# A change to a kernel

A Trainium2 kernel in raw Bass. Each change is traced through the code before it is run; then its result is given, and at the end why.

## The inputs

From the reference program:

~~~python
D_MODEL = 1024
BATCH = 1
SEQ = 512
DEPTH = 2
CHUNK = 64
N_EVEN = (DEPTH + 1) // 2
N_ODD = DEPTH // 2
GLA_HEADS = 4
GLA_DK = 64
GLA_DV = 128
GLA_GATE_RANK = 16
GLA_TAU = 16.0
SWA_Q_HEADS = 8
SWA_KV_HEADS = 2
SWA_HEAD_DIM = 64
SWA_WINDOW = 128
SWA_WINDOW_CHUNKS = SWA_WINDOW // CHUNK
ROPE_THETA = 10000.0
GDN_HEADS = 8
GDN_DK = 128
GDN_DV = 128
CONV_K = 4
CONV_CH = 2 * GDN_HEADS * GDN_DK + GDN_HEADS * GDN_DV
D_FF = ((8 * D_MODEL + 3 * 256 - 1) // (3 * 256)) * 256
ALPHA = (2 * DEPTH) ** 0.25
BETA_INIT = (8 * DEPTH) ** -0.25
LN_EPS = 1e-5
RMS_EPS = 1e-6
EVEN_WIDTHS = (GLA_HEADS * GLA_DK, GLA_HEADS * GLA_DK, GLA_HEADS * GLA_DV, GLA_GATE_RANK,
               GLA_HEADS * GLA_DV, SWA_Q_HEADS * SWA_HEAD_DIM, SWA_KV_HEADS * SWA_HEAD_DIM,
               SWA_KV_HEADS * SWA_HEAD_DIM)
EVEN_IN = sum(EVEN_WIDTHS)
EVEN_MIX = GLA_HEADS * GLA_DV + SWA_Q_HEADS * SWA_HEAD_DIM
ODD_WIDTHS = (CONV_CH, GDN_HEADS, GDN_HEADS, GDN_HEADS * GDN_DV)
def setup_inputs(seed: int = 0) -> dict:
    key = jax.random.key(seed)
    ks = jax.random.split(key, 24)
    f32 = jnp.float32
    nrm = lambda kk, shape, scale: jax.random.normal(kk, shape, f32) * scale
    dt0 = jnp.exp(jax.random.uniform(ks[10], (N_ODD, GDN_HEADS), f32, math.log(1e-3), math.log(1e-1)))
    return {
        'x': nrm(ks[0], (BATCH, SEQ, D_MODEL), 1.0),
        'ev_w_in': nrm(ks[1], (N_EVEN, D_MODEL, EVEN_IN), D_MODEL ** -0.5),
        'ev_gla_w_a2': nrm(ks[2], (N_EVEN, GLA_GATE_RANK, GLA_HEADS * GLA_DK), GLA_GATE_RANK ** -0.5),
        'ev_gla_b_a': nrm(ks[3], (N_EVEN, GLA_HEADS * GLA_DK), 0.1),
        'ev_gla_norm_g': 1.0 + nrm(ks[4], (N_EVEN, GLA_HEADS * GLA_DV), 0.02),
        'ev_swa_sinks': nrm(ks[5], (N_EVEN, SWA_Q_HEADS), 1.0),
        'ev_w_out': nrm(ks[6], (N_EVEN, EVEN_MIX, D_MODEL), BETA_INIT * EVEN_MIX ** -0.5),
        'od_w_in': nrm(ks[7], (N_ODD, D_MODEL, ODD_IN), D_MODEL ** -0.5),
        'od_conv_w': nrm(ks[8], (N_ODD, CONV_K, CONV_CH), CONV_K ** -0.5),
        'od_a_log': jnp.log(jax.random.uniform(ks[9], (N_ODD, GDN_HEADS), f32, 1.0, 16.0)),
        'od_dt_bias': dt0 + jnp.log(-jnp.expm1(-dt0)),
        'od_norm_g': 1.0 + nrm(ks[11], (N_ODD, GDN_DV), 0.02),
        'od_w_out': nrm(ks[12], (N_ODD, ODD_MIX, D_MODEL), BETA_INIT * ODD_MIX ** -0.5),
        'ffn_w_gate': nrm(ks[13], (DEPTH, D_MODEL, D_FF), D_MODEL ** -0.5),
        'ffn_w_up': nrm(ks[14], (DEPTH, D_MODEL, D_FF), D_MODEL ** -0.5),
        'ffn_w_down': nrm(ks[15], (DEPTH, D_FF, D_MODEL), BETA_INIT * D_FF ** -0.5),
        'ln1_g': 1.0 + nrm(ks[16], (DEPTH, D_MODEL), 0.02),
        'ln1_b': nrm(ks[17], (DEPTH, D_MODEL), 0.02),
        'ln2_g': 1.0 + nrm(ks[18], (DEPTH, D_MODEL), 0.02),
        'ln2_b': nrm(ks[19], (DEPTH, D_MODEL), 0.02),
    }
def setup_inputs(seed=0):
    import zlib
    import numpy as np
    out = dict(_drawn_inputs(seed))
    spreads = {}
    factors = {'ev_gla_w_a2': 3.332,
     'ev_gla_b_a': 8.0,
     'ev_gla_norm_g': 8.0,
     'ev_swa_sinks': 8.0,
     'od_norm_g': 67.017}
    for name, (base, spread) in spreads.items():
        noise = np.random.default_rng([zlib.crc32(name.encode()), seed]).standard_normal(out[name].shape)
        drawn = base * np.exp(spread * noise) if base else spread * noise
        out[name] = jnp.asarray(drawn.astype(out[name].dtype))
    for name, factor in factors.items():
        out[name] = (out[name] * factor).astype(out[name].dtype)
    return out
~~~

## The kernel

This version passes the check below. Parts that the changes do not touch are left out, as marked.

~~~python
from contextlib import ExitStack
import numpy as np
import concourse.bass as bass
from concourse import mybir
F32 = mybir.dt.float32
F32R = mybir.dt.float32r
I32 = mybir.dt.int32
ALU = mybir.AluOpType
ACT = mybir.ActivationFunctionType
AX = mybir.AxisListType.X
P = 128
D = 1024
SEQ = 512
NT = SEQ // P
KD = D // P
CH = 64
NC = SEQ // CH
DFF = ((8 * D + 3 * 256 - 1) // (3 * 256)) * 256
KF = DFF // P
# ... lines 20 to 22 left out
GH, GDK, GDV, GRANK, TAU = 4, 64, 128, 16, 16.0
QH, KVH, HD = 8, 2, 64
# ... lines 25 to 34 left out
SQ0 = GR0 + GH * GDV
# ... lines 36 to 39 left out
WCOLS = 2048
LEVELS = (1, 2, 4, 8, 16, 32, 64)
QK_AFTER = 2
def shape_constants():
# ... lines 44 to 57 left out
    keep = np.broadcast_to((np.arange(SEQ) % CH != 0).astype(np.float32), (P, SEQ))
    return {
        "c_eye": np.eye(P, dtype=np.float32),
        "c_upto": upto,
        "c_odd": np.ascontiguousarray(np.concatenate([(neg_t == 0.0).astype(np.float32), neg_t, pos_l, levels], 1)),
        "c_rope": np.ascontiguousarray(rope),
        "c_keep": np.ascontiguousarray(keep),
    }
def weight_plan(A):
    blocks = []
    def add(name, w, k0, nk, c0, width):
        view = w[k0 * P:(k0 + nk) * P, c0:c0 + width].rearrange("(k p) n -> p k n", p=P)
        blocks.append((name, k0, nk, width, view))
    def add_tm(name, w, kt, c0, width):
        k0 = 0
        while k0 < kt:
            nk = (kt - k0) % 4 or 4
            add(name, w, k0, nk, c0, width)
            k0 += nk
    ev, od = A["ev_w_in"][0], A["od_w_in"][0]
    def ffn(layer):
        g, u, d = (A[n][layer] for n in ("ffn_w_gate", "ffn_w_up", "ffn_w_down"))
        for f in range(0, KF, 2):
            add(("gate", layer, f), g, 0, KD, f * P, 256)
# ... lines 82 to 89 stand in the diff
    add_tm(("gv",), ev, KD, GV0, 512)
    add_tm(("gr",), ev, KD, GR0, 512)
    for half in range(2):
        add_tm(("mix", 0, half), A["ev_w_out"][0], KD, half * 512, 512)
    ffn(0)
    for part, c0 in ((1, OK0), (0, OQ0), (2, OV0)):
        for n in range(0, KD, 2):
            add(("conv", part * KD + n), od, 0, KD, c0 + n * P, 256)
    for half in range(2):
        add_tm(("og", half), od, KD, OG0 + half * 512, 512)
    for half in range(2):
        add_tm(("mix", 1, half), A["od_w_out"][0], KD, half * 512, 512)
    ffn(1)
    return blocks
# ... lines 104 to 109 left out
FILLED = set(FILLERS.values()) | set(TAIL_FILLERS[0]) | set(TAIL_FILLERS[1])
OG_ORDER = [FILLERS[k] for k in sorted(FILLERS) if FILLERS[k][0] == "og"]
def unit_plan():
    u = []
    tiles = range(NT)
    def ln(i):
        u.extend(("xT", i, k) for k in range(KD))
    def ffn(layer):
        for f in range(0, KF, 2):
# ... lines 119 to 126 stand in the diff
    u += [("a2", 0), ("a2", 1)] + [("gv", t) for t in tiles]
    for t in tiles:
        u += [("score", t, 0), ("score", t, 1), ("kd", t), ("gr", t), ("gattn", t), ("gstate", t, 0), ("gout", t),
# ... lines 130 to 133 left out
    u += [("mix", 0, half, t) for half in range(2) for t in tiles if ("mix", 0, half, t) not in FILLED]
    ln(1)
    ffn(0)
    ln(2)
    for i, n in enumerate(CONV_ORDER):
# ... lines 139 to 147 left out
    for t in tiles:
# ... lines 149 to 164 left out
    u += [("mix", 1, half, t) for half in range(2) for t in tiles if ("mix", 1, half, t) not in FILLED]
    ln(3)
    ffn(1)
    return {key: i for i, key in enumerate(u)}
def trunk_kernel(nc, A, out):
    blocks = weight_plan(A)
    NB = len(blocks)
    unit = unit_plan()
    first_block = {}
    for b, blk in enumerate(blocks):
        first_block.setdefault(blk[0], b)
    ctx = ExitStack()
    with ctx:
        base = (nc.sbuf_base + 63) // 64 * 64
        here = [base]
        def sb(name, shape, dt=F32, at=None):
            size = (int(np.prod(shape[1:])) * 4 + 31) // 32 * 32
            off = here[0] if at is None else at
            if at is None:
                here[0] += size
            assert off + size <= nc.sbuf_usable_end, (name, off + size)
            return nc.alloc_sbuf_tensor_at(name, shape, dt, offset=off)
        w_raw = sb("w_raw", [P, 2, WCOLS])
        w_hi = sb("w_hi", [P, 2, WCOLS], F32R)
# ... lines 189 to 195 stand in the diff
        convw = sb("convw", [P, CONV_K * 3 * KD])
        sinks = sb("sinks", [P, QH])
        a_log = sb("a_log", [P, GDN_H])
# ... lines 199 to 202 left out
        rstd = sb("rstd", [P, NT])
# ... lines 204 to 216 left out
        s_max = sb("s_max", [P, QH])
        s_snk = sb("s_snk", [P, QH])
        s_den = sb("s_den", [P, QH])
        g_mu = sb("g_mu", [P, GH])
        g_var = sb("g_var", [P, GH])
        ARENA = here[0]
        q_pad = sb("q_pad", [P, GH, SEQ])
        g_q = sb("g_q", [P, 2, SEQ])
        g_k = sb("g_k", [P, 2, SEQ])
        g_kd = sb("g_kd", [P, 2, SEQ])
# ... lines 227 to 233 stand in the diff
        g_norm = sb("g_norm", [P, GH * GDV])
        g_at = sb("g_at", [P, GH, P])
        g_kdt = sb("g_kdt", [P, 2, P])
# ... lines 237 to 239 left out
        r_tmp = sb("r_tmp", [P, 4, QH, RH])
        s_v = sb("s_v", [P, NT, KVH * HD])
        s_vsh = sb("s_vsh", [P, NT, KVH * HD])
        s_qT = sb("s_qT", [P, QH // 2, SEQ])
        s_kT = sb("s_kT", [P, 2 * KVH, CH + SEQ])
        q_rot_at = here[0]
        q_rot = sb("q_rot", [P, NT, QH * HD])
        k_pad = sb("k_pad", [P, NT, 2 * KVH, P])
        s_p = sb("s_p", [P, 2, 512], at=q_rot_at)
        s_pT = sb("s_pT", [P, 2, 512], at=q_rot_at + 4096)
        o_tm = sb("o_tm", [P, 2, D], at=q_rot_at + 8192)
        here[0] = ARENA
        h_hi = sb("h_hi", [P, KF, SEQ], F32R)
        h_lo = sb("h_lo", [P, KF, SEQ], F32R)
        ln_rows = sb("ln_rows", [P, 2, D])
        f_ab = sb("f_ab", [P, 4, SEQ])
        rows_at = ARENA + 2 * KF * SEQ * 4
        vec_rows = sb("vec_rows", [P, P], at=rows_at)
        conv_rows = sb("conv_rows", [P, P], at=rows_at + 512)
        here[0] = ARENA
        qkv = sb("qkv", [P, 3 * KD, SEQ])
        gate_s = sb("gate_s", [P, NT, D])
        o_upto = sb("o_upto", [P, P])
# ... lines 263 to 268 left out
        ba_raw = sb("ba_raw", [P, KD, P], at=here[0])
        ba_hi = sb("ba_hi", [P, KD, P], F32R, at=here[0] + KD * P * 4)
        ba_lo = sb("ba_lo", [P, KD, P], F32R, at=here[0] + 2 * KD * P * 4)
        ba_fm = sb("ba_fm", [BA, SEQ], at=here[0])
# ... lines 273 to 279 left out
        OO = sb("OO", [P, GDN_H, P])
        banks = [ctx.enter_context(nc.psum_tensor(f"bank{i}", [P, 512], F32)) for i in range(8)]
        def sem(name):
            return ctx.enter_context(nc.semaphore(name))
# ... lines 284 to 290 stand in the diff
        w_used = sem("w_used")
        consts = sem("consts")
        zeroed = sem("zeroed")
        def bank(key):
            return banks[unit[key] % 8]
        def full(e, key):
            if e is nc.vector or e is nc.scalar:
                e.drain()
            e.wait_ge(bank_full[unit[key] % 8], unit[key] // 8 + 1)
        def taken(e, key):
# ... lines 301 to 309 stand in the diff
        count = 0
        for b, (name, k0, nk, width, _) in enumerate(blocks):
            last = b + 1 == NB or blocks[b + 1][0] != name
# ... lines 313 to 318 left out
            else:
                key = {"skv": ("skv", NT - 1), "sq": ("sq", NT - 1), "gv": ("gv", NT - 1), "gr": ("gr", NT - 1),
                       "gq": ("gq", 1), "gk": ("gk", 1), "ga": ("ga",)}.get(name[0])
# ... lines 322 to 324 left out
                    key = ("conv", name[1] + 1)
                elif key is None:
# ... lines 327 to 333 stand in the diff
            "ba_landed", "ba_hi_ready", "ba_lo_ready", "ba_exp", "ba_mid", "g_ready", "dec_ready", "dec_exp", "conv_raw", "conv_silu",
            "conv_sq", "rn_ready", "gu_ready", "e_ready", "ga_arg", "gt_arg", "ga_exp", "gt_exp", "gate_ready", "eye_ready", "s0_ready", "o_sq",
# ... lines 336 to 350 left out
        tile_cols = [slice(t * P, (t + 1) * P) for t in range(NT)]
        hsl = [slice(0, Q4), slice(Q4, GDN_H)]
        N_CONST, N_CONST_ODD = 15, 4
        @block_.sync
        def _(sp):
# ... lines 356 to 369 stand in the diff
            small.append((vec_rows[64:66, :], A["ev_gla_b_a"].rearrange("l (k p) -> (l k) p", p=P)))
            small.append((conv_rows[0:96, :], A["od_conv_w"][0].rearrange("c (n p) -> (c n) p", p=P)))
            small.append((sinks[:, :], A["ev_swa_sinks"][0:1, :].broadcast_to([P, QH])))
            small.append((a_log[:, :], A["od_a_log"][0:1, :].broadcast_to([P, GDN_H])))
            small.append((dt_bias[:, :], A["od_dt_bias"][0:1, :].broadcast_to([P, GDN_H])))
            small.append((onorm_row[:, :], A["od_norm_g"][0:1, :].broadcast_to([P, P])))
            small.append((g_a2[:, :], A["ev_gla_w_a2"][0]))
            small.append((g_keep[:, :], A["c_keep"]))
            small.append((g_norm[:, :], A["ev_gla_norm_g"][0:1, :].broadcast_to([P, GH * GDV])))
            small.append((rope[:, :, :, :], A["c_rope"].rearrange("p (t c r) -> p t c r", t=NT, c=2)))
            for dst, src in small:
                sp.dma_start(dst, src).then_inc(consts, 16)
            assert len(small) == N_CONST
            def load_until(b):
                while at[0] < b:
                    load_block(at[0])
                    at[0] += 1
            def load_ln(i):
                g, v = (("ln1_g", "ln1_b"), ("ln2_g", "ln2_b"))[(i + 1) % 2]
                layer = (i - 1) // 2
                for j, nm in enumerate((g, v)):
# ... lines 391 to 396 stand in the diff
            load_until(first_block[("down", 0, 1)])
            sp.wait_ge(s["x_affine"], 2 * NT)
            load_ln(2)
            load_until(first_block[("gate", 1, 0)] + 1)
            taken(sp, ("oT", 1, NT - 1, 1))
            load_ln(3)
            load_until(first_block[("down", 1, 1)])
            sp.wait_ge(s["x_affine"], 6 * NT)
            load_ln(4)
            load_until(NB)
            for t in range(NT):
                sp.wait_ge(y_ready[t], 2)
                sp.dma_start(out[0, t * P:(t + 1) * P, :], x_tm[:, t, :]).then_inc(s["out_sent"], 16)
            sp.wait_ge(s["out_sent"], 16 * NT)
# ... lines 411 to 420 stand in the diff
                for k in range(1, KD, 2):
# ... lines 422 to 432 stand in the diff
            affine, turned = {}, {}
            for i, name in ((1, ("gate", 0, 0)), (2, ("conv", KD)), (3, ("gate", 1, 0))):
# ... lines 435 to 465 left out
            def delta_rule():
# ... lines 467 to 469 left out
                for t in range(NT):
                    for hg in range(2):
                        taken(pool, ("drow", t, hg))
                        pool.tensor_tensor(GT[:, hsl[hg], :], GU[:, hsl[hg], :],
                                           o_negt[:, :].unsqueeze(1).broadcast_to([P, 4, P]), ALU.add)\
# ... lines 475 to 485 left out
                    for name in (("og", 1), ("mix", 1, 0)):
                        if t == SPLIT_IN[name]:
                            split_lo(first_block[name])
                            split_lo(first_block[name] + 1)
# ... lines 490 to 496 stand in the diff
                if b == first_block[("gr",)] + 1:
                    for t in range(NT):
# ... lines 499 to 501 left out
                if b in turned:
                    low_parts(turned[b])
                    if turned[b] == 2:
                        pool.wait_ge(s["ba_hi_ready"], 1)
                        pool.tensor_tensor(ba_lo[:, :, :], ba_raw[:, :, :], ba_hi[:, :, :].bitcast(F32), ALU.subtract)\
                            .then_inc(s["ba_lo_ready"], 1)
                if b in affine:
                    i, t = affine[b]
                    n = 2 * (NT * (i - 1) + t)
                    full(pool, ("xT", i, KD - 1))
                    pool.wait_ge(s["ln_landed"], 32 * i)
                    pool.tensor_tensor(x_tm[:, t, :], x_tm[:, t, :], ln_rows[:, 0, :], ALU.mult)\
                        .then_inc(s["x_affine"], 1)
                    pool.wait_ge(s["x_affine"], n + 1)
                    pool.tensor_tensor(x_tm[:, t, :], x_tm[:, t, :], ln_rows[:, 1, :], ALU.add)\
# ... lines 517 to 519 left out
            pool.wait_ge(s["ln_landed"], 32 * 4)
            for t in range(NT // 2):
                pool.wait_ge(s["z_norm"], NT * 3 + t + 1)
                pool.tensor_tensor(x_tm[:, t, :], x_tm[:, t, :], ln_rows[:, 0, :], ALU.mult).then_inc(y_ready[t], 1)
                pool.wait_ge(y_ready[t], 1)
                pool.tensor_tensor(x_tm[:, t, :], x_tm[:, t, :], ln_rows[:, 1, :], ALU.add).then_inc(y_ready[t], 1)
        @block_.scalar
        def _(act):
            steps = [0]
            split = [0]
            def link(ins):
                steps[0] += 1
                ins.then_inc(s["act_step"], 1)
                act.wait_ge(s["act_step"], steps[0])
# ... lines 534 to 551 stand in the diff
                for t in range(NT):
                    act.wait_ge(s["ln_var"], NT * (i - 1) + t + 1)
                    act.activation(rstd[:, t:t + 1], mv[:, t, 1:2], ACT.Sqrt, bias=eps[:, 0:1])\
                       .then_inc(s["ln_stat"], 1)
            def round_o(layer, t):
                for i in range(2):
                    full(act, ("oT", layer, t, i))
                    act.activation(x_hi[:, 4 * i:4 * i + 4, tile_cols[t]], fm4(("oT", layer, t, i)),
                                   ACT.Copy).then_inc(s["o_hi_ready"], 1)
            def ffn(layer):
                for f in range(0, KF, 2):
                    b = first_block[("gate", layer, f)]
                    split_to(b + 1)
                    for j in range(2):
# ... lines 566 to 568 left out
                        take(act.activation(f_ab[:, j, :], bank(("gate", layer, f + j))[:, :], ACT.Silu),
                             ("gate", layer, f + j))
                    split_to(b + 2)
                    for j in range(2):
                        taken(act, ("up", layer, f + j))
                        act.activation(h_hi[:, f + j, :], f_ab[:, 2 + j, :], ACT.Copy).then_inc(s["h_hi_ready"], 1)
# ... lines 575 to 588 stand in the diff
            split_to(first_block[("gk",)])
            for n in range(2):
                full(act, ("gq", n))
                take(act.activation(g_q[:, n, :], bank(("gq", n))[:, :], ACT.Copy, scale=GDK ** -0.5), ("gq", n))
            split_to(first_block[("ga",)])
            for n in range(2):
                full(act, ("gk", n))
                take(act.activation(g_k[:, n, :], bank(("gk", n))[:, :], ACT.Copy), ("gk", n))
            split_to(first_block[("gv",)])
            full(act, ("ga",))
            take(act.activation(g_ga[:, :], bank(("ga",))[0:GRANK, :], ACT.Copy), ("ga",))
            split_to(first_block[("gv",)] + 1)
            for t in range(NT):
                full(act, ("qT", t))
                take(act.activation(s_qT[:, :, tile_cols[t]], fm4(("qT", t)), ACT.Copy), ("qT", t))
                full(act, ("kT", t))
                take(act.activation(s_kT[:, :, CH + t * P:CH + (t + 1) * P], fm4(("kT", t)), ACT.Copy), ("kT", t))
            act.wait_ge(s["a2_mid"], 2)
            link(act.activation(g_e[:, :, :], g_kd[:, :, :], ACT.Exp))
# ... lines 608 to 654 left out
            for dst, c0, n in ((o_upto, 0, P), (o_negt, P, P), (o_posl, 2 * P, P)):
                act.dma_start(dst[:, :], A["c_odd"][:, c0:c0 + n]).then_inc(consts, 16)
# ... lines 657 to 660 left out
            act.activation(ba_hi[:, :, :], ba_raw[:, :, :], ACT.Copy).then_inc(s["ba_hi_ready"], 1)
# ... lines 662 to 749 left out
            split_to(NB - 1)
            layer_norm(4)
        @block_.vector
        def _(dve):
            steps = [0]
            def link(ins):
                steps[0] += 1
                ins.then_inc(s["dve_step"], 1)
                dve.wait_ge(s["dve_step"], steps[0])
            def k4(key):
                return bank(key)[:, :].rearrange("p (k n) -> p k n", k=4)
# ... lines 761 to 764 left out
            def round_x(i):
                gcol = 32 * ((i + 1) % 2) + 8 * ((i - 1) // 2)
                def low(k):
                    dve.wait_ge(s["x_hi_ready"], KD * i + k + 1)
                    dve.tensor_tensor(x_lo[:, k, :], f_ab[:, k % 4, :], x_hi[:, k, :].bitcast(F32), ALU.subtract)\
                       .then_inc(s[("x_lo_even", "x_lo_odd")[k % 2]], 1)
                for k in range(KD):
                    full(dve, ("xT", i, k))
# ... lines 773 to 787 stand in the diff
                    cols = x_hi[:, 4 * i:4 * i + 4, tile_cols[t]].bitcast(F32)
                    take(dve.tensor_tensor(x_lo[:, 4 * i:4 * i + 4, tile_cols[t]], k4(("oT", layer, t, i)), cols,
                                           ALU.subtract), ("oT", layer, t, i))
            def layer_norm(i, group, layer):
                def normalise(t):
                    dve.wait_ge(s["ln_stat"], NT * (i - 1) + t + 1)
                    link(dve.reciprocal(rstd[:, t:t + 1], rstd[:, t:t + 1]))
                    if i == 4 and t >= NT // 2:
                        dve.wait_ge(s["ln_landed"], 32 * 4)
                        dve.scalar_tensor_tensor(x_tm[:, t, :], x_tm[:, t, :], mv[:, t, 0:1], ln_rows[:, 0, :],
                                                 ALU.subtract, ALU.mult).then_inc(y_ready[t], 1)
                        dve.wait_ge(y_ready[t], 1)
                        dve.scalar_tensor_tensor(x_tm[:, t, :], x_tm[:, t, :], rstd[:, t:t + 1], ln_rows[:, 1, :],
                                                 ALU.mult, ALU.add).then_inc(y_ready[t], 1)
                        return
                    dve.tensor_scalar(x_tm[:, t, :], x_tm[:, t, :], mv[:, t, 0:1], rstd[:, t:t + 1],
                                      ALU.subtract, ALU.mult).then_inc(s["z_norm"], 1)
                for half in range(2):
                    for t in range(NT):
                        if (group, layer, half, t) not in FILLED:
                            add_sublayer(i, group, layer, half, t)
                        if half:
                            dve.wait_ge(s["half_stats"], 2 * NT * (i - 1) + NT + t + 1)
                            dve.bn_aggr(mv[:, t, :], stats[:, t, :, :].rearrange("p a b -> p (a b)"))\
                               .then_inc(s["ln_var"], 1)
                            if t:
                                normalise(t - 1)
                normalise(NT - 1)
            def add_sublayer(i, group, layer, half, t):
# ... lines 817 to 822 stand in the diff
                taken(dve, key)
                dve.bn_stats(stats[:, t, half, :], cols).then_inc(s["half_stats"], 1)
            def ffn(layer):
                for f in range(KF):
                    n = layer * KF + f
                    taken(dve, ("gate", layer, f))
                    full(dve, ("up", layer, f))
                    take(dve.tensor_tensor(f_ab[:, 2 + f % 2, :], bank(("up", layer, f))[:, :], f_ab[:, f % 2, :],
                                           ALU.mult), ("up", layer, f))
# ... lines 832 to 840 stand in the diff
            def rotate(src, dst, t, heads):
                cos = over_heads(rope[:, t, 0, :], heads)
                sin = over_heads(rope[:, t, 1, :], heads)
                a, b, c, d = (r_tmp[:, i, 0:heads, :] for i in range(4))
                dve.tensor_tensor(a, src[:, :, 0:RH], cos, ALU.mult)
                dve.tensor_tensor(b, src[:, :, RH:HD], sin, ALU.mult)
                dve.tensor_tensor(c, src[:, :, RH:HD], cos, ALU.mult)
                link(dve.tensor_tensor(d, src[:, :, 0:RH], sin, ALU.mult))
# ... lines 849 to 854 stand in the diff
                last = rotate(src, even[:, :, 0, 0:HD], t, KVH)
                take(last, ("skv", t))
                taken(dve, ("skv", t))
                dve.tensor_copy(even[:, :, 1, HD:P], even[:, :, 0, 0:HD]).then_inc(s["k_rotated"], 1)
# ... lines 859 to 868 stand in the diff
                     ("a2", n))
                taken(dve, ("a2", n))
# ... lines 871 to 873 left out
            link(dve.scalar_tensor_tensor(g_kd[:, :, :], g_B[:, :, :], 0.0, g_e[:, :, :], ALU.min, ALU.subtract))
            for n in range(2):
                dve.tensor_tensor_scan(g_B[:, n, :], g_keep[:, :], g_kd[:, n, :], 0.0, ALU.mult, ALU.add)\
# ... lines 877 to 879 left out
            for n in range(2):
                bv = g_B[:, n, :].rearrange("p (c l) -> p c l", l=CH)
                ins = dve.tensor_tensor(s_p[:, n, :].rearrange("p (c l) -> p c l", l=CH),
                                        bv[:, :, CH - 1:CH].broadcast_to([P, NC, CH]), bv, ALU.subtract)
            ins.then_inc(s["g_gate"], 1)
            dve.wait_ge(s["g_exp"], 1)
            taken(dve, ("gq", 1))
            for e in range(2):
                rows = slice(e * GDK, (e + 1) * GDK)
# ... lines 889 to 897 left out
            for t in range(NT):
# ... lines 899 to 940 left out
                sq = r_tmp[:, 0:2, :, :].rearrange("p a b c -> p (a b c)")
                link(dve.tensor_tensor(sq, o_tm[:, t % 2, 0:512], o_tm[:, t % 2, 0:512], ALU.mult))
                dve.tensor_reduce(g_var[:, :], heads4(sq), AX, ALU.add).then_inc(s["o_var"], 1)
# ... lines 944 to 967 left out
            for i, n in enumerate(CONV_ORDER):
# ... lines 969 to 971 left out
                for back in range(1, CONV_K):
                    tap = (CONV_K - 1 - back) * 3 * KD + n
                    dst = conv_acc(i)[:, back:]
# ... lines 975 to 1019 left out
            def out_square_sum(t):
                for hg in range(2):
                    dve.wait_ge(s["o_sq"], 2 * t + hg + 1)
                    dve.tensor_reduce(oms[:, hsl[hg]], M1[:, hsl[hg], :], AX, ALU.add).then_inc(s["ov_ready"], 1)
# ... lines 1024 to 1028 left out
            for t in range(NT):
# ... lines 1030 to 1118 left out
                for hg in H if t < NT - 1 else ():
                    key = ("kv", t, hg)
                    full(dve, key)
                    for h in range(4 * hg, 4 * hg + 4):
                        ins = dve.scalar_tensor_tensor(ST[:, h, :], ST[:, h, :], edl[:, h:h + 1],
                                                       k4(key)[:, h % 4, :], ALU.mult, ALU.add)
# ... lines 1125 to 1132 left out
            round_x(3)
# ... lines 1134 to 1136 left out
        def _(pe):
            def fill(key):
# ... lines 1139 to 1141 left out
                return bank(key)
            def done(ins, key):
                ins.then_inc(bank_full[unit[key] % 8], 1)
            def mm3(out_ap, st, mv_, start, stop):
                pe.matmul(out_ap, st[0], mv_[0], start=start, stop=False)
# ... lines 1147 to 1155 stand in the diff
                return tuple(w[:, b % 2, at_:at_ + width] for w in (w_hi, w_lo))
            def xcols(k, cols):
                return x_hi[:, k, cols], x_lo[:, k, cols]
            def hcols(k, cols):
                return h_hi[:, k, cols], h_lo[:, k, cols]
            ALL = slice(0, SEQ)
            def fm_block(b, keys, fresh=None, width=P):
# ... lines 1163 to 1165 left out
                for n, k in steps:
                    if n == 0:
                        weights_there(b, k)
                    if fresh is not None and n == 0:
                        low_part_there(pe, fresh, k)
                    ps = fill(keys[n]) if k == 0 else bank(keys[n])
# ... lines 1172 to 1174 left out
            def tm_group(name, wait_k, src=xcols, kt=KD, in_turn=False, tiles=range(NT)):
                b = first_block[name]
                while b < NB and blocks[b][0] == name:
                    _, k0, nk, width, _v = blocks[b]
                    steps = [(kk, t) for kk in range(nk) for t in tiles]
                    if in_turn and k0 + nk == kt:
                        steps = [(kk, t) for t in tiles for kk in range(nk)]
                    waited = -1
                    for kk, t in steps:
                        if kk > waited:
                            weights_there(b, kk)
                            wait_k(k0 + kk)
                            waited = kk
                        key = (*name, t)
                        ps = fill(key) if k0 + kk == 0 else bank(key)
                        ins = mm3(ps[:, 0:width], src(k0 + kk, tile_cols[t]), weights(b, kk, 0, width),
                                  k0 + kk == 0, k0 + kk == kt - 1)
                        if k0 + kk == kt - 1:
                            done(ins, key)
                    if k0 + nk < kt:
                        ins.then_inc(w_used, 1)
                    b += 1
            def no_wait(k):
# ... lines 1198 to 1208 left out
                done(ins, key)
            def filler(t, place):
                if (t, place) in FILLERS:
# ... lines 1212 to 1221 stand in the diff
                        if t == NT - 1:
                            done(ins, ("xT", i, k))
            def turn_o(layer, t):
                for i in range(2):
# ... lines 1226 to 1231 left out
                    for j in range(4):
                        k = 4 * i + j
                        src = o_tm[:, t % 2, k * P:(k + 1) * P] if layer == 0 else OO[:, k, :]
                        ins = pe.transpose(ps[:, j * P:(j + 1) * P], src, eye[:, :])
                    done(ins, ("oT", layer, t, i))
            def mix_and_norm(layer):
                def have(k):
                    taken(pe, ("oT", layer, NT - 1, k // 4))
                for half in range(2):
                    tiles = [t for t in range(NT) if ("mix", layer, half, t) not in FILLED]
                    tm_group(("mix", layer, half), have, in_turn=half == 1, tiles=tiles)
                turn_x(2 * layer + 1)
            def ffn(layer):
                for f in range(0, KF, 2):
                    fresh = 2 * layer + 1 if f == 0 else None
                    b = first_block[("gate", layer, f)]
                    fm_block(b, [("gate", layer, f), ("gate", layer, f + 1)], fresh)
                    fm_block(b + 1, [("up", layer, f), ("up", layer, f + 1)])
                def have(k):
# ... lines 1251 to 1264 stand in the diff
            for t in range(NT):
                ps = fill(("qT", t))
                taken(pe, ("sq", t))
                for j in range(4):
                    ins = pe.transpose(ps[:, j * P:(j + 1) * P], q_rot[:, t, j * P:(j + 1) * P], eye[:, :])
# ... lines 1270 to 1272 left out
                for j in range(4):
                    ins = pe.transpose(ps[:, j * P:(j + 1) * P], k_pad[:, t, j, :], eye[:, :])
# ... lines 1275 to 1279 left out
            tm_group(("gv",), no_wait)
# ... lines 1281 to 1405 left out
            for t in range(NT):
# ... lines 1407 to 1479 left out
                for hg in H:
                    taken(pe, ("ws", t, hg))
                    taken(pe, ("qk", t, hg))
                    ps = bank(("o", t, hg))
# ... lines 1484 to 1499 left out
def kernel(**inputs):
    import concourse.bacc as bacc
    from concourse.bass_utils import run_bass_kernel_spmd
    nc = bacc.Bacc("TRN2", target_bir_lowering=False, num_devices=1)
# ... lines 1504 to 1509 stand in the diff
    out = nc.dram_tensor("out_dram", (1, SEQ, D), F32, kind="ExternalOutput").ap()
    trunk_kernel(nc, views, out)
    r = run_bass_kernel_spmd(nc, [arrays], core_ids=[0])
    return r.results[0]["out_dram"]
~~~

## The check

Each version is built for the chip and then run in the instruction-level simulator with its race detector on. The run must end, and the outputs must be finite and agree with the reference within bounds. A version can fail by a data race, a semaphore race, a deadlock, NaN or inf, wrong values, a read of memory that it has not written, or a refusal by the build. The simulator fills memory that was never written with NaN and refuses most reads of bytes that still belong to an earlier tile.

## Change 1, to the kernel above

~~~diff
--- before.py
+++ after.py
@@ -82,8 +82,8 @@
             add(("up", layer, f), u, 0, KD, f * P, 256)
         for half in range(2):
             add_tm(("down", layer, half), d, KF, half * 512, 512)
+    add_tm(("sq",), ev, KD, SQ0, 512)
     add(("skv",), ev, 0, KD, SKV0, 2 * KVH * HD)
-    add_tm(("sq",), ev, KD, SQ0, 512)
     add(("gq",), ev, 0, KD, GQ0, 256)
     add(("gk",), ev, 0, KD, GK0, 256)
     add(("ga",), ev, 0, KD, GA0, P)
@@ -119,8 +119,7 @@
             u.extend([("gate", layer, f), ("gate", layer, f + 1), ("up", layer, f), ("up", layer, f + 1)])
         for half in range(2):
             u.extend(("down", layer, half, t) for t in tiles)
-    ln(0)
-    u += [("skv", t) for t in tiles] + [("const", 0), ("const", 1)] + [("sq", t) for t in tiles]
+    u += [("sq", t) for t in tiles] + [("skv", t) for t in tiles] + [("const", 0), ("const", 1)]
     u += [("gq", 0), ("gq", 1), ("gk", 0), ("gk", 1), ("ga",)]
     for t in tiles:
         u += [("qT", t), ("kT", t)]
@@ -189,7 +188,9 @@
         w_lo = sb("w_lo", [P, 2, WCOLS], F32R)
         x_hi = sb("x_hi", [P, KD, SEQ], F32R)
         x_lo = sb("x_lo", [P, KD, SEQ], F32R)
+        x_at = here[0]
         x_tm = sb("x_tm", [P, NT, D])
+        x_fm = sb("x_fm", [P, KD, SEQ], at=x_at)
         eye = sb("eye", [P, P])
         small0 = here[0]
         lnc = sb("lnc", [P, 66])
@@ -227,7 +228,9 @@
         g_B = sb("g_B", [P, 2, SEQ])
         g_e = sb("g_e", [P, 2, SEQ])
         g_v = sb("g_v", [P, NT, GH * GDV])
+        g_r_at = here[0]
         g_r = sb("g_r", [P, NT, GH * GDV])
+        warm = sb("warm", [P, SEQ], F32R, at=g_r_at)
         g_ga = sb("g_ga", [GRANK, SEQ])
         g_a2 = sb("g_a2", [GRANK, GH * GDK])
         g_keep = sb("g_keep", [P, SEQ])
@@ -284,7 +287,8 @@
         bank_full = [sem(f"bank_full{i}") for i in range(8)]
         bank_taken = [sem(f"bank_taken{i}") for i in range(8)]
         w_landed = [sem(f"w_landed{i}") for i in range(2)]
-        x_landed = [sem(f"x_landed{t}") for t in range(NT)]
+        x_fm_landed = [sem(f"x_fm_landed{k}") for k in range(KD)]
+        w_first = [sem(f"w_first{k}") for k in range(4)]
         y_ready = [sem(f"y_ready{t}") for t in range(NT)]
         w_hi_ready = sem("w_hi_ready")
         w_lo_ready = sem("w_lo_ready")
@@ -301,9 +305,14 @@
             e.wait_ge(bank_taken[unit[key] % 8], unit[key] // 8 + 1)
         def take(ins, key):
             ins.then_inc(bank_taken[unit[key] % 8], 1)
-        def half_cols(b, half):
+        def pieces(b):
             _, _, nk, width, _v = blocks[b]
-            return slice(0, nk // 2 * width) if half == 0 else slice(nk // 2 * width, nk * width)
+            n = nk if b == 0 else 2
+            return [slice(i * nk // n * width, (i + 1) * nk // n * width) for i in range(n)]
+        def split_count(b, i):
+            return i + 1 if b == 0 else 2 * b + 2 + i + 1
+        def split_all(b):
+            return split_count(b, len(pieces(b)) - 1)
         def low_part_there(e, i, k):
             e.wait_ge(s[("x_lo_even", "x_lo_odd")[k % 2]], KD // 2 * i + k // 2 + 1)
         block_end = []
@@ -327,7 +336,7 @@
                     key = (*name, NT - 1)
                 block_end.append((bank_full[unit[key] % 8], unit[key] // 8 + 1))
         s = {n: sem(n) for n in (
-            "eye_landed", "ln_landed", "x_hi_ready", "x_lo_even", "x_lo_odd", "z_norm", "half_stats", "ln_stat", "ln_var",
+            "eye_landed", "x_landed", "ln_landed", "warm_ready", "x_hi_ready", "x_lo_even", "x_lo_odd", "z_norm", "half_stats", "ln_stat", "ln_var",
             "x_affine", "out_sent", "act_step", "dve_step", "o_hi_ready", "h_hi_ready", "h_lo_ready",
             "sv_copied", "sv_shifted", "k_rotated", "a2_exp", "a2_mid", "g_scan", "g_exp", "g_gate",
             "k_decayed", "q_gated", "k_gated", "s_shift", "s_prob", "o_var", "o_rstd", "o_even", "gr_ready",
@@ -356,14 +365,14 @@
             def load_block(b):
                 name, k0, nk, width, view = blocks[b]
                 if b >= 2:
-                    sp.wait_ge(w_lo_ready, 2 * (b - 1))
+                    sp.wait_ge(w_lo_ready, split_all(b - 2))
                 dst = w_raw[:, b % 2, 0:nk * width].rearrange("p (k n) -> p k n", k=nk)
                 sp.dma_start(dst, view).then_inc(w_landed[b % 2], 16)
-            load_block(0)
+            for k in range(KD):
+                sp.dma_start(x_fm[:, k, :], A["x_fm"][k * P:(k + 1) * P, :]).then_inc(x_fm_landed[k], 16)
+                if k == 4:
+                    load_block(1)
             sp.dma_start(eye[:, :], A["c_eye"]).then_inc(s["eye_landed"], 16)
-            for t in range(NT):
-                sp.dma_start(x_tm[:, t, :], A["x"][0, t * P:(t + 1) * P, :]).then_inc(x_landed[t], 16)
-            load_block(1)
             small = [(upto[:, :], A["c_upto"])]
             for i, nm in enumerate(("ln1_g", "ln1_b", "ln2_g", "ln2_b")):
                 small.append((vec_rows[16 * i:16 * i + 16, :], A[nm].rearrange("l (k p) -> (l k) p", p=P)))
@@ -391,6 +400,10 @@
                     sp.dma_start(ln_rows[:, j, :], A[nm][layer:layer + 1, :].broadcast_to([P, D]))\
                       .then_inc(s["ln_landed"], 16)
             at = [2]
+            load_until(first_block[("gk",)])
+            low_part_there(sp, 0, KD - 2)
+            low_part_there(sp, 0, KD - 1)
+            sp.dma_start(x_tm[:, :, :], A["x"][0].rearrange("(t p) d -> p t d", p=P)).then_inc(s["x_landed"], 16)
             load_until(first_block[("gate", 0, 0)] + 1)
             taken(sp, ("oT", 0, NT - 1, 1))
             load_ln(1)
@@ -411,10 +424,8 @@
         @block_.gpsimd
         def _(pool):
             def split_lo(b):
-                name, k0, nk, width, _v = blocks[b]
-                for half in range(2):
-                    c = half_cols(b, half)
-                    pool.wait_ge(w_hi_ready, 2 * b + half + 1)
+                for i, c in enumerate(pieces(b)):
+                    pool.wait_ge(w_hi_ready, split_count(b, i))
                     pool.tensor_tensor(w_lo[:, b % 2, c], w_raw[:, b % 2, c], w_hi[:, b % 2, c].bitcast(F32),
                                        ALU.subtract).then_inc(w_lo_ready, 1)
             def low_parts(i):
@@ -422,11 +433,13 @@
                     pool.wait_ge(s["x_hi_ready"], KD * i + k + 1)
                     pool.tensor_tensor(x_lo[:, k, :], f_ab[:, k % 4, :], x_hi[:, k, :].bitcast(F32), ALU.subtract)\
                         .then_inc(s["x_lo_odd"], 1)
+            split_lo(0)
+            split_lo(1)
+            pool.memset(s_vsh[:, :, :], 0.0).then_inc(zeroed, 1)
+            pool.memset(s_kT[:, :, 0:CH], 0.0).then_inc(zeroed, 1)
             pool.memset(q_pad[:, :, :], 0.0).then_inc(zeroed, 1)
             pool.memset(g_at[:, :, :], 0.0).then_inc(zeroed, 1)
             pool.memset(g_S[:, :, :, :], 0.0).then_inc(zeroed, 1)
-            pool.memset(s_kT[:, :, 0:CH], 0.0).then_inc(zeroed, 1)
-            pool.memset(s_vsh[:, :, :], 0.0).then_inc(zeroed, 1)
             pool.memset(ones[:, :], 1.0).then_inc(zeroed, 1)
             pool.memset(eps[:, 0:1], LN_EPS).then_inc(zeroed, 1)
             pool.memset(eps[:, 1:2], RMS_EPS).then_inc(zeroed, 1)
@@ -490,7 +503,7 @@
                     if t + 1 < NT:
                         prepare(t + 1)
                 gate_output(NT - 1)
-            for b in range(NB):
+            for b in range(2, NB):
                 if first_block[("og", 1)] <= b < first_block[("mix", 1, 1)]:
                     continue
                 split_lo(b)
@@ -534,18 +547,15 @@
             def split_to(b):
                 while split[0] <= min(b, NB - 1):
                     i = split[0]
-                    act.wait_ge(w_landed[i % 2], 16 * (i // 2 + 1))
+                    act.wait_ge(w_landed[i % 2], 16 * (i // 2 + i % 2))
                     if i >= 2:
                         act.wait_ge(*block_end[i - 2])
-                        act.wait_ge(w_lo_ready, 2 * (i - 1))
-                    for half in range(2):
-                        c = half_cols(i, half)
+                        act.wait_ge(w_lo_ready, split_all(i - 2))
+                    for c in pieces(i):
                         act.activation(w_hi[:, i % 2, c], w_raw[:, i % 2, c], ACT.Copy).then_inc(w_hi_ready, 1)
                     split[0] += 1
             def round_x(i):
                 for k in range(KD):
-                    if i == 0 and k == 3:
-                        split_to(first_block[("sq",)])
                     taken(act, ("xT", i, k))
                     act.activation(x_hi[:, k, :], f_ab[:, k % 4, :], ACT.Copy).then_inc(s["x_hi_ready"], 1)
             def layer_norm(i):
@@ -575,14 +585,29 @@
                     split_to(b + 3)
             def fm4(key):
                 return bank(key)[:, :].rearrange("p (k n) -> p k n", k=4)
+            _, _, nk, width, view = blocks[0]
+            for kk, c in enumerate(pieces(0)):
+                act.dma_start(w_raw[:, 0, c], view[:, kk, :]).then_inc(w_first[kk], 16)
+            act.wait_ge(s["warm_ready"], 1)
+            act.activation(rstd[:, 0:1], warm[:, 0:1].bitcast(F32), ACT.Copy)
+            def round_first(k):
+                act.wait_ge(x_fm_landed[k], 16)
+                act.activation(x_hi[:, k, :], x_fm[:, k, :], ACT.Copy).then_inc(s["x_hi_ready"], 1)
+            for kk, c in enumerate(pieces(0)):
+                act.wait_ge(w_first[kk], 16)
+                act.activation(w_hi[:, 0, c], w_raw[:, 0, c], ACT.Copy).then_inc(w_hi_ready, 1)
+                round_first(kk)
+            split[0] = 1
+            round_first(4)
+            split_to(1)
+            for k in range(5, KD):
+                round_first(k)
+            split_to(first_block[("gq",)])
             act.wait_ge(zeroed, 8)
-            split_to(0)
-            round_x(0)
             for t in range(NT):
                 full(act, ("skv", t))
                 act.activation(s_v[:, t, :], bank(("skv", t))[:, KVH * HD:2 * KVH * HD], ACT.Copy)\
                    .then_inc(s["sv_copied"], 1)
-            split_to(first_block[("sq",)] + 1)
             act.wait_ge(s["sv_copied"], NT)
             act.dma_start(s_vsh[CH:P, :, :], s_v[0:CH, :, :]).then_inc(s["sv_shifted"], 16)
             act.dma_start(s_vsh[0:CH, 1:NT, :], s_v[CH:P, 0:NT - 1, :]).then_inc(s["sv_shifted"], 16)
@@ -773,15 +798,10 @@
                     if k >= 4:
                         low_part_there(dve, i, k - 4)
                     src = bank(("xT", i, k))[:, :]
-                    if i == 0:
-                        take(dve.tensor_copy(f_ab[:, k % 4, :], src), ("xT", i, k))
-                    else:
-                        take(dve.tensor_scalar(f_ab[:, k % 4, :], src, lnc[:, gcol + k:gcol + k + 1],
-                                               lnc[:, gcol + 16 + k:gcol + 17 + k], ALU.mult, ALU.add), ("xT", i, k))
-                    if k and (k % 2 or i == 0):
+                    take(dve.tensor_scalar(f_ab[:, k % 4, :], src, lnc[:, gcol + k:gcol + k + 1],
+                                           lnc[:, gcol + 16 + k:gcol + 17 + k], ALU.mult, ALU.add), ("xT", i, k))
+                    if k % 2:
                         low(k - 1)
-                if i == 0:
-                    low(KD - 1)
             def round_o(layer, t):
                 for i in range(2):
                     dve.wait_ge(s["o_hi_ready"], 2 * (NT * layer + t) + i + 1)
@@ -817,6 +837,8 @@
                 key = (group, layer, half, t)
                 if i > 1:
                     dve.wait_ge(s["x_affine"], 2 * NT * (i - 2) + 2 * (t + 1))
+                else:
+                    dve.wait_ge(s["x_landed"], 16)
                 full(dve, key)
                 cols = x_tm[:, t, half * 512:(half + 1) * 512]
                 take(dve.scalar_tensor_tensor(cols, cols, ALPHA, bank(key)[:, :], ALU.mult, ALU.add), key)
@@ -832,9 +854,11 @@
                     dve.wait_ge(s["h_hi_ready"], n + 1)
                     dve.tensor_tensor(h_lo[:, f, :], f_ab[:, 2 + f % 2, :], h_hi[:, f, :].bitcast(F32), ALU.subtract)\
                        .then_inc(s["h_lo_ready"], 1)
-            round_x(0)
-            low_part_there(dve, 0, KD - 2)
-            low_part_there(dve, 0, KD - 1)
+            dve.memset(warm[:, :].bitcast(F32), 0.0).then_inc(s["warm_ready"], 1)
+            for k in range(KD):
+                dve.wait_ge(s["x_hi_ready"], k + 1)
+                dve.tensor_tensor(x_lo[:, k, :], x_fm[:, k, :], x_hi[:, k, :].bitcast(F32), ALU.subtract)\
+                   .then_inc(s[("x_lo_even", "x_lo_odd")[k % 2]], 1)
             dve.memset(k_pad[:, :, :, :].rearrange("p a b c -> p (a b c)"), 0.0).then_inc(zeroed, 1)
             dve.wait_ge(zeroed, 9)
             dve.wait_ge(consts, 16 * N_CONST)
@@ -849,6 +873,10 @@
                 dve.tensor_tensor(dst[:, :, 0:RH], a, b, ALU.subtract)
                 return dve.tensor_tensor(dst[:, :, RH:HD], c, d, ALU.add)
             for t in range(NT):
+                full(dve, ("sq", t))
+                dst = q_rot[:, t, :].rearrange("p (h d) -> p h d", h=QH)
+                take(rotate(bank(("sq", t))[:, :].rearrange("p (h d) -> p h d", h=QH), dst, t, QH), ("sq", t))
+            for t in range(NT):
                 dve.wait_ge(s["sv_copied"], t + 1)
                 even = k_pad[:, t, :, :].rearrange("p (g e) c -> p g e c", e=2)
                 src = bank(("skv", t))[:, 0:KVH * HD].rearrange("p (h d) -> p h d", h=KVH)
@@ -859,10 +887,6 @@
             for i, (dst, n) in enumerate(((lnc, 66), (convw, 96))):
                 full(dve, ("const", i))
                 take(dve.tensor_copy(dst[:, 0:n], bank(("const", i))[:, 0:n]), ("const", i))
-            for t in range(NT):
-                full(dve, ("sq", t))
-                dst = q_rot[:, t, :].rearrange("p (h d) -> p h d", h=QH)
-                take(rotate(bank(("sq", t))[:, :].rearrange("p (h d) -> p h d", h=QH), dst, t, QH), ("sq", t))
             for n in range(2):
                 full(dve, ("a2", n))
                 take(dve.tensor_scalar(g_B[:, n, :], bank(("a2", n))[:, :], lnc[:, 64 + n:65 + n], None, ALU.add),
@@ -1147,9 +1171,9 @@
                 pe.matmul(out_ap, st[0], mv_[1], start=False, stop=False)
                 return pe.matmul(out_ap, st[1], mv_[0], start=False, stop=stop)
             def weights_there(b, kk):
-                nk = blocks[b][2]
-                if kk in (0, nk // 2):
-                    pe.wait_ge(w_lo_ready, 2 * b + (1 if kk == 0 else 2))
+                nk, n = blocks[b][2], len(pieces(b))
+                if kk % (nk // n) == 0:
+                    pe.wait_ge(w_lo_ready, split_count(b, kk // (nk // n)))
             def weights(b, kk, c0, width):
                 n = blocks[b][3]
                 at_ = kk * n + c0
@@ -1212,10 +1236,7 @@
                     tile_of(FILLERS[t, place])
             def turn_x(i):
                 for t in range(NT):
-                    if i == 0:
-                        pe.wait_ge(x_landed[t], 16)
-                    else:
-                        pe.wait_ge(s["z_norm"], NT * (i - 1) + t + 1)
+                    pe.wait_ge(s["z_norm"], NT * (i - 1) + t + 1)
                     for k in range(KD):
                         ps = fill(("xT", i, k)) if t == 0 else bank(("xT", i, k))
                         ins = pe.transpose(ps[:, tile_cols[t]], x_tm[:, t, k * P:(k + 1) * P], eye[:, :])
@@ -1251,14 +1272,16 @@
                     pe.wait_ge(s["h_lo_ready"], layer * KF + k + 1)
                 for half in range(2):
                     tm_group(("down", layer, half), have, hcols, KF, in_turn=half == 1)
+            pe.wait_ge(s["warm_ready"], 1)
+            for _ in range(8):
+                pe.matmul(bank(("skv", NT - 1))[:, :], warm[:, 0:P], warm[:, :], start=True, stop=True)
+            tm_group(("sq",), lambda k: low_part_there(pe, 0, k))
+            tm_group(("skv",), no_wait)
             pe.wait_ge(s["eye_landed"], 16)
-            turn_x(0)
-            tm_group(("skv",), lambda k: low_part_there(pe, 0, k))
             pe.wait_ge(consts, 16 * N_CONST)
             for i, (src, n) in enumerate(((vec_rows, 66), (conv_rows, 96))):
                 ps = fill(("const", i))
                 done(pe.transpose(ps[:, 0:n], src[0:n, :], eye[0:n, 0:n]), ("const", i))
-            tm_group(("sq",), no_wait)
             fm_block(first_block[("gq",)], [("gq", 0), ("gq", 1)])
             fm_block(first_block[("gk",)], [("gk", 0), ("gk", 1)])
             fm_block(first_block[("ga",)], [("ga",)])
@@ -1504,6 +1527,7 @@
     arrays, views = {}, {}
     given = {n: np.ascontiguousarray(inputs[n]) for n in _INS}
     given.update(shape_constants())
+    given["x_fm"] = np.ascontiguousarray(given["x"][0].T)
     for name, a in given.items():
         arrays[name + "_dram"] = a
         views[name] = nc.dram_tensor(name + "_dram", a.shape, mybir.dt.from_np(a.dtype), kind="ExternalInput").ap()
~~~

### Trace

1. The diff, in order.
- `weight_plan`, `unit_plan`: `sq` comes before `skv`, and `ln(0)` is gone. Units: sq 0-3, skv 4-7, const 8-9, gq from 10. Blocks: sq 0 and 1, skv 2, gq 3, gk 4, ga 5.
- Allocation: `x_fm` overlays `x_tm`; `warm` (F32R) overlays `g_r`.
- Semaphores: `x_fm_landed[k]`, `w_first[k]`, `x_landed`, `warm_ready`. `half_cols` becomes `pieces`/`split_count`/`split_all`.
- SP: loads x_fm, block 1 and the constants; loads x_tm later. Block 0 is loaded by ACT.
- Pool: `split_lo(0)` and `split_lo(1)` first; the memsets are reordered and the loop starts at 2.
- ACT: a block 0 DMA, a warm read, `round_first`, then `split_to(3)`, then `wait_ge(zeroed, 8)`.
- DVE: a warm memset, x_lo from x_fm, q rotation before k rotation and before the const copies.
- PE: eight warm matmuls, `sq`, `skv`, then the const transposes. The host adds `x_fm`.

2. Do the split counts agree? Block 0 has nk = 4, so 4 pieces of 512 columns and counts 1..4. Block 1 gives 2+2+i+1 = 5, 6; block 2 gives 7, 8. ACT adds 4+2+2 to `w_hi_ready`, and Pool the same to `w_lo_ready`. `split_all(0)` = 4 and `split_all(1)` = 6. PE at block 0 waits for kk+1 on each kk; at block 1, nk//n = 2, so kk = 0 and 2 wait for 5 and 6. Last block: 2·NB+2 on both sides. The counts close.

3. Does `w_landed` still count? Block 0 no longer increments `w_landed[0]`. `16 * (i // 2 + i % 2)` gives i=1: 16, i=2: 16, i=3: 32, i=4: 32, matching the arrivals. Block 2's DMA waits for `w_lo_ready` 4, after Pool has read all of raw slot 0; ACT's own reads precede that through `w_hi_ready`. Closed.

4. Inputs: x_fm[k] is [128, 512] from rows k·128 of x transposed, which is the layout that the turned x had. `round_first(k)` waits for 16 on its own semaphore. DVE waits for `x_hi_ready` k+1 and increments even and odd 4 times each, so later bases `KD // 2 * i` hold. PE waits for the low part, which carries the high part with it. Closed.

5. Can the x_tm DMA overwrite x_fm too early? SP first waits for `low_part_there(sp, 0, 6)` and 7; DVE is a strict FIFO and waited for ACT's reads, so every reader is finished. The first x_tm use in `add_sublayer` has `dve.wait_ge(s["x_landed"], 16)`. Closed.

6. Warm: DVE writes 512 floats through a bitcast and both ACT and PE wait for `warm_ready`. The PSUM target is bank 7, unit 7, written next by PE's own skv group with start=True. g_r is written after the gr matmuls, later on PE. The F32R operands come from an F32 memset; the Trainium skill does not say that this is refused.

7. Deadlock? ACT `split_to(3)`: block 2 needs block 0's end and `w_lo_ready` 4; block 3 needs sq full and 6. PE sq needs only blocks 0-1 and x_lo 0..7, all supplied earlier. Pool reaches `split_lo(2)` after its memsets, and they wait for nothing. No cycle appears.

8. `zeroed`. Pool now issues s_vsh, s_kT, q_pad, g_at, g_S, ones, eps, eps: eight increments. DVE adds a ninth with k_pad: `dve.memset(k_pad...).then_inc(zeroed, 1)`. ACT has `act.wait_ge(zeroed, 8)`. Is 8 still necessarily Pool's eight? Before the change ACT waited for 8 ahead of `round_x(0)`, and DVE's k_pad memset lay behind the low parts that depend on that rounding. So the ninth increment could not arrive before the wait passed.

9. Now ACT does all eight `round_first` calls before the wait. After x_lo[7] DVE goes straight to k_pad, with no wait on ACT's wait or on Pool's memsets. Does something ACT does earlier order Pool's memsets? `split_to(3)` waits for `w_lo_ready` at most 6, given by `split_lo(1)`, which Pool issues before the memsets. The sq completion depends on x_lo and on blocks 0-1 only. skv does depend on `split_lo(2)`, behind the memsets, but ACT's `full(act, ("skv", t))` comes after the wait. So seven Pool increments plus DVE's, or eight of Pool's, can both satisfy the 8. This is a wait that different increments can meet. The engines are unsynchronised, so no page-given order closes it. The reordering puts s_vsh and s_kT first, so their data is probably safe even with one increment missing, yet the wait itself stays ambiguous. DVE's own `wait_ge(zeroed, 9)` needs all nine and is unambiguous.

10. A second place: constants and q_rot. `vec_rows` lies at ARENA + 2·22·512·4 = ARENA+90112, with `conv_rows` ending at 91136. In the first layout g_kdt ends at 55296; with X bytes for the lines left out, q_rot spans 80896+X to 89088+X and k_pad follows it. DVE's k_pad memset is not ordered with the vec_rows DMA, in the passing version too, so k_pad must start at 91136 or later: X ≥ 2048. If X is at most about 9 KiB, the rows lie at least partly inside q_rot.

11. Previously sq ran after the const transposes, so the q rotation followed the last read of vec_rows. Now DVE rotates q once sq is full, while PE proceeds through skv and only then transposes vec_rows. Nothing orders those reads before the q_rot writes. With an overlap this would be a data race and wrong layer-norm and conv constants. X is not printed (g_S and probably rope), so this stays likely rather than proven. If X is larger, the rows fall in s_kT, whose columns from CH on are written after `kT`, safely there.

12. Remaining places: `sq` and `skv` banks 0-7 are first-round fills; const takes units 8 and 9 and reuses banks 0-1 after DVE's sq takes, which DVE issues before the copies. The DVE order sq, skv, const matches PE's order. The s_vsh DMAs follow the `sv_copied` wait. No further fault.

13. Weighing: step 9 follows from printed lines on every schedule, since the ordering is absent, and ACT's wait comes early, before PE reads the constants. Step 11 rests on an unseen size, and its conflict shows only after skv. The forecast is that the semaphore race on `zeroed` is reported first, with a data race on vec_rows as the runner-up.

Verdict before the run: it fails with a semaphore race (chance of passing: 10 in 100).

### Result

The version failed with a semaphore race.

~~~text
SemaphoreRace: Activation (I-1064) waits for semaphore $138 zeroed >= 8, which can be met by Pool (I-403) (incremented it to 1), Pool (I-404) (incremented it to 2), Pool (I-405) (incremented it to 3), Pool (I-406) (incremented it to 4), Pool (I-407) (incremented it to 5), Pool (I-408) (incremented it to 6), Pool (I-409) (incremented it to 7), Pool (I-410) (incremented it to 8) and also by Pool (I-403) (incremented it to 1), Pool (I-404) (incremented it to 2), Pool (I-405) (incremented it to 3), Pool (I-406) (incremented it to 4), Pool (I-407) (incremented it to 5), Pool (I-408) (incremented it to 6), Pool (I-409) (incremented it to 7), DVE (I-2639) (incremented it to 9): on hardware the wait may pass after either.
~~~

## Trying a fix

Steps 8 and 9 found it: Activation (I-1064) waits for 8, while Pool (I-403 to I-410) and DVE (I-2639, the `k_pad` memset) supply nine. Waiting for 9 needs them all. Step 11's likely overlap is mended too: both row tiles move into `g_r`, behind `warm`.

~~~diff
--- before.py
+++ after.py
@@ -258,6 +258,6 @@
         f_ab = sb("f_ab", [P, 4, SEQ])
         rows_at = ARENA + 2 * KF * SEQ * 4
-        vec_rows = sb("vec_rows", [P, P], at=rows_at)
-        conv_rows = sb("conv_rows", [P, P], at=rows_at + 512)
+        vec_rows = sb("vec_rows", [P, P], at=g_r_at + 4096)
+        conv_rows = sb("conv_rows", [P, P], at=g_r_at + 4608)
         here[0] = ARENA
         qkv = sb("qkv", [P, 3 * KD, SEQ])
@@ -604,5 +604,5 @@
                 round_first(k)
             split_to(first_block[("gq",)])
-            act.wait_ge(zeroed, 8)
+            act.wait_ge(zeroed, 9)
             for t in range(NT):
                 full(act, ("skv", t))
~~~

Only all nine increments meet a wait for 9, and DVE's ninth needs just the eight roundings that ACT issues earlier, so no cycle arises. The rows take bytes 4096 to 5120 of the 8192 in `g_r`, clear of `warm`'s 2048; `g_r` is likely written only after the `gr` matmuls, which follow the constant transposes on PE. The remaining risk is an ordering in left-out lines. Chance of passing: 80 in 100.

The patched version failed with a data race.

~~~text
RaceCondition: Single-core race (core 0)
WRITE(r_tmp_101) without proper synchronization with prior op READ(r_tmp_101) which is DVE instruction #33, but this WRITE is only synchronized with DVE instructions through #32.
Prior Instruction I-2676 : DVE TensorTensor wait:S[dve_step]>=4 out=[dt.float32@q_rot_106_set+1536:[[2048, 128], [64, 8], [1, 32]]] in=[dt.float32@r_tmp_101_set:[[1024, 128], [1, 256]], dt.float32@r_tmp_101_set+256:[[1024, 128], [1, 256]]] op=AluOpType.subtract 
Current Instruction I-2679 : DVE TensorTensor wait:S[sv_copied]>=1 out=[dt.float32@r_tmp_101_set:[[1024, 128], [1, 64]]] in=[dt.float32@bank4_set:[[512, 128], [64, 2], [1, 32]], dt.float32@rope_100_set:[[256, 128], [0, 2], [1, 32]]] op=AluOpType.mult 
~~~

### A second try, on top of the first

The first fault is gone; another that it hid now shows. I-2676 is the `ALU.subtract` in the last `sq` rotation: its output is `q_rot_106_set+1536`, tile 3, and it reads a and b of `r_tmp`. I-2679 is the first multiply of the `skv` rotation and overwrites a. Its wait on `sv_copied` orders it behind ACT, and DVE's own order reaches only instruction #32, while the reader is #33. Between `sq` rotations `full` drains DVE; between `skv` rotations `taken` waits for the last add. Change 1 put the `sq` loop directly before `skv`, where neither stands. The repair waits once for the take of `("sq", NT - 1)`: it sits on the add that follows the subtract. The const and `a2` steps after the loop already begin with `full`.

~~~diff
--- before.py
+++ after.py
@@ -877,4 +877,5 @@
                 dst = q_rot[:, t, :].rearrange("p (h d) -> p h d", h=QH)
                 take(rotate(bank(("sq", t))[:, :].rearrange("p (h d) -> p h d", h=QH), dst, t, QH), ("sq", t))
+            taken(dve, ("sq", NT - 1))
             for t in range(NT):
                 dve.wait_ge(s["sv_copied"], t + 1)
~~~

Bank 3's first take is the add of rotation 3, issued before the wait, so the wait cannot deadlock. Bank 3's next take is ACT's for `("gq", 1)`, behind a PE fill that likely waits for the first take, so the count stays unambiguous. The `skv` loop orders its own rotations by this same pattern. A further hidden race among left-out lines, or around the moved rows, remains possible. Chance of passing: 82 in 100.

The patched version passed the check.

The run confirms that both reported races are gone; it says nothing of a chip, where the patched version was not run. The `zeroed` wait is unambiguous but now orders ACT behind the `k_pad` memset too, which gives up that overlap; putting the memset on `dve_step` with `link`, and lowering both printed waits for 9 on `zeroed` to 8, would likely spare it, though left-out lines may wait on `zeroed` too. Moving the rows rests on left-out sizes, no run tested it alone, and so it is not proven. The fill's wait behind `("gq", 1)` was a guess too.

## Why change 1 failed

The deciding rule, one set of increments per wait, comes from the first message. Before the change ACT waited ahead of `round_x(0)`, and DVE reached `k_pad` only after low parts that need that rounding.

The runs showed a second fault. A later DVE instruction that, like I-2679, does not itself read the bytes may overwrite what an earlier DVE instruction reads only when a wait or a drain stands between them; this rule comes from the second message. Before the change the first `skv` rotation had no rotation ahead of it, and the `sq` loop followed the const copies and began with `full`, which drains.

At the `zeroed` wait only the checker objects. Just Pool's eighth memset, `eps[:, 1:2]`, could be missing, while `s_vsh` and `s_kT` are cleared first. ACT next waits for `full(act, ("skv", t))`, which needs `split_lo(2)`, issued after all memsets. Each Q7 core finishes its share of one instruction before the next, and an instruction completes only when all eight have, as the Trainium skill's GPSIMD page says.

The trace in hindsight. Steps 8 and 9 decided the first run. Step 9's "probably safe" can be made firm through `split_lo(2)`. Step 12 ends "No further fault", which the second message contradicts: it checked the banks and the order of `sq`, `skv` and const, but not the scratch tile `r_tmp` that two rotations share. Step 13's runner-up was the rows, and the race that showed was on `r_tmp`.

Steps 10 and 11 rest on the left-out size X. Recounted, `q_rot` spans 80896+X to 89088+X and the rows 90112 to 91136, so they overlap when X is between 1024 and 10240. No run settles this fault, because the first try already moved the rows. The patched version keeps them in `g_r`, past the 2048 bytes of `warm`.

To carry over. When a wait on a semaphore shared by two engines is moved later, list every increment that can now arrive before it, and check whether more than one set can meet the count, even where the data is ordered by another path. When loops are reordered, look at each new neighbour pair for scratch that both use and for the drain or wait that used to stand between them.
